# A change to a kernel

A Trainium2 kernel in Tile. Each change is traced through the code before it is run; then its result is given, and at the end why.

## The inputs

From the reference program:

~~~python
D_MODEL = 1024
BATCH = 1
SEQ = 128
DEPTH = 2
DEC_BATCH = 1
DEC_SEQ = 512
PAST_LEN = 128
GRID_W = 64
N_SSD_LAYERS = (DEPTH + 1) // 2
N_FNET_LAYERS = DEPTH // 2
SSD_HEAD_DIM = 64
SSD_HEADS = D_MODEL // SSD_HEAD_DIM
D_SSD = SSD_HEADS * SSD_HEAD_DIM
SSD_STATE = 128
SSD_GROUPS = 4
SSD_CONV = 5
SSD_CHUNK = 128
CONF_CH = D_MODEL
CONF_KERNEL = 31
FNET_GROUPS = 8
D_FF = ((8 * D_MODEL // 3 + 127) // 128) * 128
FFN_CONV = 3
N_MOD = 6
EPS = 1e-6
D_XBC = D_SSD + 2 * SSD_GROUPS * SSD_STATE
D_IN = D_SSD + D_XBC + 2 * SSD_HEADS + 2 * CONF_CH
DT_MIN = 1e-3
DT_MAX = 1e-1
kernel_name = "hybrid_ssd_conformer_fnet_prefix_step"
~~~

The reference program's inputs, by name, type and shape:

~~~text
x_prompt: float32 [1, 128, 1024]
x_sample: float32 [1, 512, 1024]
c: float32 [1, 1024]
state_ssd: float32 [1, 1, 2, 16, 64, 128]
c_ctx: float32 [1024]
w_mod: float32 [2, 1024, 6144]
b_mod: float32 [2, 6144]
g_mix: float32 [2, 1024]
g_ffn: float32 [2, 1024]
w_in: float32 [1, 1024, 5152]
ssd_conv_w: float32 [1, 5, 2048]
ssd_conv_b: float32 [1, 2048]
ssd_dt_bias: float32 [1, 2, 16]
ssd_a_log: float32 [1, 2, 16]
ssd_d: float32 [1, 16]
ssd_norm: float32 [1, 1024]
conf_conv_w: float32 [1, 31, 1024]
conf_conv_b: float32 [1, 1024]
conf_ln_g: float32 [1, 1024]
conf_ln_b: float32 [1, 1024]
w_out: float32 [1, 2048, 1024]
fnet_w: float32 [1, 1024, 1024]
fnet_b: float32 [1, 1024]
ffn_w_up: float32 [2, 1024, 5632]
ffn_conv_w: float32 [2, 3, 3, 5632]
ffn_w_down: float32 [2, 2816, 1024]
norm_f: float32 [1024]
~~~

## The kernel

This version passes the check below.

~~~python
from contextlib import ExitStack
import numpy as np
import concourse.bass as bass
import concourse.tile as tile
from concourse import mybir
F32 = mybir.dt.float32
F32R = mybir.dt.float32r
I32 = mybir.dt.int32
AF = mybir.ActivationFunctionType
ALU = mybir.AluOpType
MULT, ADD, SUB, MIN, MAX = ALU.mult, ALU.add, ALU.subtract, ALU.min, ALU.max
P = 128
D = 1024
KD = D // P
NP_, NS = 128, 512
T = NP_ + NS
D_FF = 2816
NFF = D_FF // P
GRID_W = 64
ROWS = NS // GRID_W
EPS = 1e-6
CK = 31
LOW = 2000
DTAT = 1
ZMID = 0
CPAIRS = ((0,), (1, 2), (3, 4), (5, 6), (7,))
DTAT2 = 4
SCPE = (0,)
MODAT = (13, 14, 15, 16)
LN0 = 16
UP = (18, 18, 19, 19)
CROW = 15
VMODS = {17: 2, 18: 2, 19: 2}
YMODS = (4, 4, 2, 0, 0, 0, 0, 0)
MRAW = 3
BDOWN = (2,) * 8
BUP = {1: 2, 3: 2, 5: 2, 9: 2, 15: 2}
FB = 9
FIRST = (0, NFF, 1)
CHUNKS = ((6, 0), (7, 2), (5, 2), (4, 4))
ZFIRST = 0
ZLEAD = 1
PAD = CK // 2
UW = PAD + NP_ + PAD + NS
OW = UW - PAD
SB = NP_ + PAD
COLS = ((0, NP_, 0), (NP_, NS, 1))
BASE = 192
ALL = (0, 1, T)
SEGS = ((0, 1, 320), (320, 1, 320))
RUNS = ((0, 3, P), (P, 2, P))
def size(s):
    return s[1] * s[2]
def flat(ap, s):
    return ap if s[1] == 1 else ap.rearrange("p (r w) -> p r w", w=s[2])
def tok(ap, s):
    t0, n, w = s
    return ap[:, t0:t0 + w] if n == 1 else ap[:, 0:T].rearrange("p (r w) -> p r w", w=w)[:, t0 // w::2, :]
def part(ps, s, off=0, sub=None):
    o = (512 if s[0] else 512 - size(s) if s != ALL else BASE) + off
    sub = sub or s
    return flat(ps[:, o:o + size(sub)], sub)
def pieces(s):
    t0, n, w = s
    if n > 1:
        return [((0, 1, w), 0, 0), ((2 * w, n - 1, w), w, 1)] if t0 == 0 else [(s, 0, 1)]
    out = []
    for c0, cn, j in COLS:
        lo, hi = max(t0, c0), min(t0 + w, c0 + cn)
        if lo < hi:
            out.append(((lo, 1, hi - lo), lo - t0, j))
    return out
_VEC = [
    ("g_mix", 2 * 8), ("g_ffn", 2 * 8), ("conf_ln_g", 8), ("ssd_norm", 8), ("norm_f", 8),
    ("b_mod", 2 * 48), ("ssd_conv_w", 5 * 16), ("ssd_conv_b", 16),
    ("conf_conv_w", CK * 8), ("conf_conv_b", 8), ("conf_ln_b", 8), ("fnet_b", 8),
]
NGAIN = 56
VOFF = {}
_o = 0
for _n, _c in _VEC:
    VOFF[_n] = _o
    _o += _c
NV = _o
def build(nc, A, O, dbg=None):
    with tile.TileContext(nc) as tc, ExitStack() as st:
        _body(nc, tc, st, A, O, dbg or {})
def _body(nc, tc, st, A, O, dbg):
    PS = bass.MemoryType.PSUM
    one = st.enter_context(tc.tile_pool(name="one", bufs=1))
    wp = st.enter_context(tc.tile_pool(name="wp", bufs=3))
    big = st.enter_context(tc.tile_pool(name="big", bufs=3))
    sm = st.enter_context(tc.tile_pool(name="sm", bufs=2))
    psa = st.enter_context(tc.tile_pool(name="psa", bufs=3, space=PS))
    psm_ = tc.tile_pool(name="psm", bufs=2, space=PS)
    psm = psm_.__enter__()
    dr = st.enter_context(tc.tile_pool(name="dr", bufs=1, space=bass.MemoryType.DRAM))
    V, S, G, PE = nc.vector, nc.scalar, nc.gpsimd, nc.tensor
    state = {"n": 0, "pool": None}
    def acc():
        state["n"] += 1
        pool, tag = (state["pool"], "accm") if state["pool"] and state["n"] % 4 == 0 else (psa, "acc")
        return pool.tile([P, 1024], F32, tag=tag, name=tag)
    def misc():
        return acc()[:, 0:512] if state["pool"] else psm.tile([P, 512], F32, tag="misc", name="misc")
    cond = one.tile([P, KD, 2], F32, name="cond")
    S.dma_start(cond, A["cond"])
    vec = one.tile([P, NV], F32, name="vec")
    S.dma_start(vec, A["vec"])
    con = one.tile([P, 3 * P], F32, name="con")
    S.dma_start(con, A["consts"])
    ident = con[:, 0:P]
    masks = con[:, P:3 * P].rearrange("p (d q) -> p d q", d=2)
    V.tensor_scalar_mul(vec[:, 0:NGAIN], vec[:, 0:NGAIN], -0.5 / D)
    def vc(name, i):
        return vec[:, VOFF[name] + i:VOFF[name] + i + 1]
    def vs(name, i, n):
        return vec[:, VOFF[name] + i:VOFF[name] + i + n]
    ones = one.tile([P, P], F32, name="ones")
    V.memset(ones, 1.0)
    eps = one.tile([P, 1], F32, name="eps")
    V.memset(eps, EPS)
    def big_tile(dt, name):
        return big.tile([P, KD, T], dt, tag="big", name=name)
    def mark(name):
        if "_mark" in dbg:
            dbg["_mark"](name, nc.get_next_instruction_name())
    def dump(name, ap):
        if name in dbg:
            nc.sync.dma_start(dbg[name], ap)
    def weights(src, m, k0=0, nk=KD):
        raw = wp.tile([P, nk, P], F32, tag="raw", name="raw", bufs=5)
        nc.sync.dma_start(raw, src[m][:, k0:k0 + nk, :])
        return split(raw)
    def split(raw, pool=wp, tags=("wh", "wl"), bufs=3):
        shape = list(raw.shape)
        wh = pool.tile(shape, F32R, tag=tags[0], name="wh", bufs=bufs)
        S.copy(wh, raw)
        wl = pool.tile(shape, F32R, tag=tags[1], name="wl", bufs=bufs)
        G.tensor_tensor(wl, raw, wh.bitcast(F32), op=SUB)
        return wh, wl
    def mtile_k(ps, w, act, k, n, segs=SEGS):
        (wh, wl), (ah, al) = w, act
        for p, (wt, at) in enumerate(((wh, ah), (wh, al), (wl, ah))):
            for s in segs:
                PE.matmul(part(ps, s), lhsT=wt[:, k, :], rhs=tok(at, s), start=(k == 0 and p == 0), stop=(k == n - 1 and p == 2))
    def mtile(ps, w, acts, segs=SEGS):
        for k, act in enumerate(acts):
            mtile_k(ps, w, act, k, len(acts), segs)
    def acts_of(h, l, ks=range(KD)):
        return [(h[:, k, 0:T], l[:, k, 0:T]) for k in ks]
    sc_ = one.tile([P, KD, 2], F32, name="sc_")
    S.activation(sc_, cond, AF.Silu)
    modc = [one.tile([P, 48, 2], F32, name=f"modc{l}") for l in range(2)]
    modA = [[one.tile([P, KD, 2], F32, name=f"A{l}{w}") for w in range(2)] for l in range(2)]
    def mod_tensor(pool, l, w):
        raw = pool.tile([P, KD, P], F32, tag="raw", name="mraw", bufs=MRAW if pool is not wp else 5)
        nc.sync.dma_start(raw, A["w_mod"][l][w])
        ps = misc()
        for k in range(KD):
            PE.matmul(ps[0:2, 0:P], lhsT=sc_[:, k, :], rhs=raw[:, k, :], start=(k == 0), stop=(k == KD - 1))
        mr = sm.tile([P, 384], F32, tag="sqt", name="mrow", bufs=3)[0:2, 0:P]
        S.copy(mr, ps[0:2, 0:P])
        def columns():
            pt = misc()
            PE.transpose(pt[:, 0:2], mr, ident[0:2, 0:2])
            V.tensor_scalar(modc[l][:, w, :], pt[:, 0:2], vc("b_mod", 48 * l + w), None, op0=ADD)
        return columns
    def cond_rows(pool, **kw):
        rows = [pool.tile([P, D], F32, name=f"crow{j}", **kw) for j in range(2)]
        for j in range(2):
            nc.sync.dma_start(rows[j], A["condr"][j:j + 1, :].broadcast_to([P, D]))
        return rows
    def mod_vector(raw, junk, crow, l, i):
        nc.sync.dma_start(raw, A["w_modT"][l][P * i:P * i + P, :])
        n = D // junk.shape[-1]
        m = sm.tile([P, 4], F32, tag="mm", name="mm")
        for j in range(2):
            for o in range(n):
                cs_ = slice(D // n * o, D // n * (o + 1))
                V.scalar_tensor_tensor(junk, in0=raw[:, cs_], scalar=1.0, in1=crow[j][:, cs_], op0=MULT, op1=MULT,
                                       accum_out=m[:, 2 * o + j:2 * o + j + 1])
        b = vc("b_mod", 48 * l + i)
        if n == 1:
            V.tensor_scalar(modc[l][:, i, :], m[:, 0:2], b, None, op0=ADD)
        else:
            V.scalar_tensor_tensor(modc[l][:, i, :], in0=m[:, 0:2], scalar=b, in1=m[:, 2:4], op0=ADD, op1=ADD)
    def mod_scale(l, which, gname, ks=slice(0, KD)):
        a = modA[l][which]
        k0, n = ks.start, ks.stop - ks.start
        V.scalar_tensor_tensor(a[:, ks, :], in0=modc[l][:, 24 * which + 8 + k0:24 * which + 8 + k0 + n, :], scalar=1.0,
                               in1=vs(gname, 8 * l + k0, n)[:, :, None].broadcast_to([P, n, 2]), op0=ADD, op1=MULT)
        return a
    def rsqrt_table(after):
        t = sm.tile([P, 1], F32, tag="gb", name="tab")
        S.activation(t, after, AF.Abs_reciprocal_sqrt, scale=0.0, bias=eps)
    def rstd(ps, out):
        n = out.shape[-1]
        y = sm.tile([P, 384], F32, tag="sqt", name="ry", bufs=3)[:, 0:n]
        S.activation(y, ps, AF.Abs_reciprocal_sqrt, scale=1.0 / D, bias=eps)
        V.tensor_tensor(out, y, y, op=MULT)
        V.scalar_tensor_tensor(out, in0=ps, scalar=D * EPS, in1=out, op0=ADD, op1=MULT)
        V.scalar_tensor_tensor(out, in0=out, scalar=-3.0 * D, in1=y, op0=ADD, op1=MULT)
    def square_tile(s):
        return flat(sm.tile([P, 384], F32, tag="sqt", name="sqt", bufs=3)[:, 0:size(s)], s)
    class SumSq:
        def __init__(self, bc=None):
            self.a = sm.tile([P, T], F32, tag="ssq", name="ssq", bufs=1)
            self.last = {}
            self.bc = bc or sm.tile([P, T], F32, tag="yss", name="bc", bufs=1)
        def add(self, x_ap, k, s):
            if k == 0:
                t = tok(self.a, s)
            else:
                t = square_tile(s)
            S.activation(t, tok(x_ap, s), AF.Square)
            if k == KD - 1:
                self.last[s] = t
            elif k:
                V.tensor_tensor(tok(self.a, s), tok(self.a, s), t, op=ADD)
        def finish(self, s, o):
            ps = misc()[:, 0:size(s)]
            for i, a in enumerate((tok(self.a, s), self.last[s])):
                PE.matmul(flat(ps, s), lhsT=ones, rhs=a, start=(i == 0), stop=(i == 1))
            bc = self.bc[:, o:o + size(s)]
            rstd(ps, bc)
            return bc
    def modulated(t, x, bc, a, k, s):
        for sub, o, j in pieces(s):
            V.scalar_tensor_tensor(tok(t, sub), in0=tok(x[:, k, :], sub), scalar=a[:, k, j:j + 1],
                                   in1=flat(bc[:, o:o + size(sub)], sub), op0=MULT, op1=MULT)
    def norm_split(x, bc, a, sh, k, xh, xl, s):
        t = sm.tile([P, T], F32, tag="hmt", name="hmt", bufs=2)
        modulated(t, x, bc, a, k, s)
        for sub, o, j in pieces(s):
            S.activation(tok(xh[:, k, :], sub), tok(t, sub), AF.Identity, bias=sh[:, k, j:j + 1])
            V.scalar_tensor_tensor(tok(xl[:, k, :], sub), in0=tok(t, sub), scalar=sh[:, k, j:j + 1],
                                   in1=tok(xh[:, k, :], sub).bitcast(F32), op0=ADD, op1=SUB)
    def residual(x, m, ps, gt, s):
        for sub, o, j in pieces(s):
            last = V.scalar_tensor_tensor(tok(x[:, m, :], sub), in0=part(ps, s, o, sub), scalar=gt[:, m, j:j + 1],
                                          in1=tok(x[:, m, :], sub), op0=MULT, op1=ADD)
        return last
    def product(src, k0, acts, segs, after, tiles=range(KD)):
        for m in tiles:
            ps = acc()
            mtile(ps, weights(src, m, k0, len(acts)), acts, segs)
            after(m, ps)
    def ffn_norm(l, x):
        a2, sh2 = mod_scale(l, 1, "g_ffn"), modc[l][:, 24:32, :]
        xh, xl = big_tile(F32R, "xh"), big_tile(F32R, "xl")
        def then(bc, s):
            mark(f"ffnorm{l}")
            for k in range(KD):
                norm_split(x, bc, a2, sh2, k, xh, xl, s)
        return xh, xl, then
    def by_segment(src, k0, acts, x, gt, segs, then):
        ss = SumSq()
        for i, s in enumerate(segs):
            def after(m, ps):
                residual(x, m, ps, gt, s)
                ss.add(x[:, m, :], m, s)
                if m == 0:
                    rsqrt_table(x[:, m, s[0]:s[0] + 1])
            product(src, k0, acts, (s,), after)
            then(ss.finish(s, i * size(segs[0])), s)
    def transition(src, k0, acts, x, gt, then):
        n = len(acts) // 2
        product(src, k0, acts[:n], SEGS, lambda m, ps: residual(x, m, ps, gt, ALL))
        by_segment(src, k0 + n, acts[n:], x, gt, SEGS, then)
    mark("startup")
    w_in = A["w_in"]
    xin = big_tile(F32, "xin")
    xh, xl = big_tile(F32R, "xh"), big_tile(F32R, "xl")
    acts = acts_of(xh, xl)
    sh, a1 = modc[0][:, 0:8, :], modA[0][0]
    with tc.tile_pool(name="sp", bufs=1) as sp:
        for k in range(0, KD, 2):
            nc.sync.dma_start(xin[:, k:k + 2, 0:T], A["xT"][:, k:k + 2, :])
        crow = cond_rows(sp)
        rsqrt_table(eps)
        junk = sp.tile([P, D], F32, name="junk0")
        ss = SumSq()
        for k in range(KD):
            for s in SEGS:
                ss.add(xin[:, k, :], k, s)
        bc0 = ss.bc
        for s in SEGS:
            ss.finish(s, s[0])
        for t in crow:
            S.activation(t, t, AF.Silu)
        def first_weights(src, m):
            raw = wp.tile([P, KD, src.shape[-1]], F32, tag="raw", name="raw", bufs=5)
            nc.sync.dma_start(raw, src[m])
            return split(raw, sp, (f"fh{m}", f"fl{m}"), 1)
        mods = {}
        def mod_start(k):
            if k < KD:
                mods[k] = [mod_tensor(sp, 0, w) for w in ((k, 8 + k) if k in SCPE else (k,))]
                if k not in SCPE:
                    raw = sp.tile([P, D], F32, tag="rawv", name="rawv", bufs=MRAW)
                    mod_vector(raw, junk, crow, 0, 8 + k)
        def norm_tile(k):
            if k < KD:
                for f in mods[k]:
                    f()
                mod_scale(0, 0, "g_mix", slice(k, k + 1))
                norm_split(xin, bc0, a1, sh, k, xh, xl, ALL)
        mod_start(0)
        mod_start(1)
        norm_tile(0)
        first = [(acc()[0:32, :], first_weights(A["w_dt"], 0)), (acc(), first_weights(w_in, 32)), (acc(), weights(w_in, 24))]
        for k in range(KD):
            mod_start(k + 2)
            norm_tile(k + 1)
            for ps, w in first:
                mtile_k(ps, w, acts[k], k, KD)
        pd, pg0, pa0 = (ps for ps, _ in first)
    dump("xh", xh.bitcast(F32)[:, :, 0:T])
    mx = tc.tile_pool(name="mx", bufs=1)
    mxp = mx.__enter__()
    def t640(name):
        return mxp.tile([P, T], F32, tag="t640", name=name, bufs=5)
    mark("dt")
    rows = mxp.tile([P, 80], F32, name="rows")
    S.dma_start(rows, A["rows"].broadcast_to([P, 80]))
    dtb, alog, dsk = rows[:, 0:32], rows[:, 32:64], rows[:, 64:80]
    def h640(name):
        return sm.tile([P, T], F32, tag="hmt", name=name, bufs=2)
    def s160(name):
        return mxp.tile([P, 5, 32], F32, name=name)
    dtr = h640("dtr")
    S.copy(dtr[0:32, :], pd[0:32, BASE:BASE + T])
    dt, la, acs, eacs, dte, cdec = (s160(n) for n in ("dt", "la", "acs", "eacs", "dte", "cdec"))
    nega = mxp.tile([P, 32], F32, name="nega")
    acsd = dr.tile([2, 32, T], F32, name="acsd")
    def time_steps():
        mark("dt")
        pt = misc()
        for c in range(5):
            PE.transpose(pt[:, 32 * c:32 * c + 32], dtr[0:32, P * c:P * c + P], ident[0:32, 0:32])
        dtmp = [h640("dtmp0"), h640("dtmp1")]
        x_, e_, den, r_, r2, pol = (dtmp[i // 4][:, 160 * (i % 4):160 * (i % 4) + 160].rearrange("p (c w) -> p c w", c=5) for i in range(6))
        for c in range(5):
            V.tensor_tensor(x_[:, c, :].rearrange("p (g d h) -> p g d h", g=4, d=2),
                            pt[:, 32 * c:32 * c + 32].rearrange("p (d g h) -> p g d h", d=2, g=4),
                            dtb.rearrange("p (g d h) -> p g d h", g=4, d=2), op=ADD)
        S.activation(e_, x_, AF.Abs)
        S.activation(e_, e_, AF.Exp, scale=-1.0)
        S.activation(nega, alog, AF.Exp)
        V.tensor_scalar_add(den, e_, 2.0)
        V.reciprocal(den, den)
        V.tensor_tensor(r_, e_, den, op=MULT)
        V.tensor_tensor(r2, r_, r_, op=MULT)
        V.tensor_scalar(pol, r2, 2.0 / 17, 2.0 / 15, op0=MULT, op1=ADD)
        for n in (13, 11, 9, 7, 5, 3, 1):
            V.tensor_tensor(pol, pol, r2, op=MULT)
            V.tensor_scalar_add(pol, pol, 2.0 / n)
        V.tensor_tensor(pol, pol, r_, op=MULT)
        V.scalar_tensor_tensor(dt, in0=x_, scalar=0.0, in1=pol, op0=MAX, op1=ADD)
        V.scalar_tensor_tensor(la, in0=dt, scalar=-1.0, in1=nega[:, None, :].broadcast_to([P, 5, 32]), op0=MULT, op1=MULT)
        dump("dt", dt)
    def time_steps2():
        mark("dt")
        lav = la.rearrange("p c (g d h) -> p c g d h", g=4, d=2)
        pc = misc()
        for d in range(2):
            PE.matmul(pc[:, 80 * d:80 * d + 80], lhsT=masks[:, d, :], rhs=lav[:, :, :, d, :], start=True, stop=True)
        PE.matmul(pc[:, 160:320], lhsT=ones, rhs=la.rearrange("p c w -> p (c w)"), start=True, stop=True)
        for d in range(2):
            V.tensor_copy(acs.rearrange("p c (g d h) -> p c g d h", g=4, d=2)[:, :, :, d, :],
                          pc[:, 80 * d:80 * d + 80].rearrange("p (c g h) -> p c g h", c=5, g=4))
        S.activation(eacs, acs, AF.Exp)
        S.activation(cdec, pc[:, 160:320].rearrange("p (c w) -> p c w", c=5), AF.Exp)
        V.tensor_tensor(dte, pc[:, 160:320].rearrange("p (c w) -> p c w", c=5), acs, op=SUB)
        S.activation(dte, dte, AF.Exp)
        V.tensor_tensor(dte, dte, dt, op=MULT)
        for d in range(2):
            pr = acc()
            for c in range(5):
                PE.matmul(pr[0:32, P * c:P * c + P], lhsT=la[:, c, :], rhs=masks[:, d, :], start=True, stop=True)
            ar = h640("ar")
            S.copy(ar[0:32, :], pr[0:32, 0:T])
            S.dma_start(acsd[d], ar[0:32, :])
        mark("glu")
    mark("glu")
    ut = big.tile([P, KD * UW + PAD], F32, tag="bigu", name="u", bufs=1)
    u = ut[:, PAD:PAD + KD * UW].rearrange("p (k w) -> p k w", w=UW)[:, :, 0:T]
    uv = ut[:, 0:KD * UW].rearrange("p (k w) -> p k w", w=UW)
    for o in (0, PAD + NP_):
        V.memset(uv[:, :, o:o + PAD], 0.0)
    V.memset(ut[:, KD * UW:], 0.0)
    usum = sm.tile([P, T], F32, tag="ssq", name="usum", bufs=1)
    def long_conv(pair):
        o = {i: mxp.tile([P, OW], F32, tag="lc", name="lc", bufs=2) for i in pair}
        for k in range(CK - 1):
            for i in pair:
                w, x = vc("conf_conv_w", 8 * k + i), ut[:, UW * i + k:UW * i + k + OW]
                if k == 0:
                    V.tensor_scalar(o[i], x, w, vc("conf_conv_b", i), op0=MULT, op1=ADD)
                else:
                    V.scalar_tensor_tensor(o[i], in0=x, scalar=w, in1=o[i], op0=MULT, op1=ADD)
        for b0, n, _ in COLS:
            for i in pair:
                at = PAD * (1 if b0 else 0) + b0
                V.scalar_tensor_tensor(u[:, i, b0:b0 + n], in0=ut[:, UW * i + at + CK - 1:UW * i + at + CK - 1 + n],
                                       scalar=vc("conf_conv_w", 8 * (CK - 1) + i), in1=o[i][:, at:at + n], op0=MULT, op1=ADD)
    for i in range(8):
        if i == 0:
            pg, pa = pg0, pa0
        else:
            pg = acc()
            mtile(pg, weights(w_in, 32 + i), acts)
        sg = t640("sg")
        S.activation(sg, pg[:, BASE:BASE + T], AF.Sigmoid)
        if i:
            pa = acc()
            mtile(pa, weights(w_in, 24 + i), acts)
        V.tensor_tensor(uv[:, i, PAD:PAD + NP_], pa[:, BASE:BASE + NP_], sg[:, 0:NP_], op=MULT)
        V.tensor_tensor(uv[:, i, 2 * PAD + NP_:2 * PAD + T], pa[:, BASE + NP_:BASE + T], sg[:, NP_:T], op=MULT)
        if i == DTAT:
            time_steps()
        if i == DTAT2:
            time_steps2()
    mark("conv31")
    with tc.high_priority(offset=-LOW):
        for pair in CPAIRS:
            long_conv(pair)
            done = [i for p in CPAIRS[:CPAIRS.index(pair)] for i in p]
            for i in pair:
                if len(done) == 1:
                    G.tensor_tensor(usum, u[:, done[0], :], u[:, i, :], op=ADD)
                elif done and not (pair == CPAIRS[-1] and i == pair[-1]):
                    G.tensor_tensor(usum, usum, u[:, i, :], op=ADD)
                done.append(i)
    dump("u", u[:, :, 0:T])
    mark("x")
    yT = big_tile(F32, "yT")
    yss = sm.tile([P, T], F32, tag="yss", name="yss", bufs=1)
    def gate(k):
        ps = acc()
        mtile(ps, weights(w_in, k), acts)
        S.activation(yT[:, k, :], ps[:, BASE:BASE + T], AF.Silu)
    def short_conv(m, name):
        ps = acc()
        mtile(ps, weights(w_in, KD + m), acts)
        a = t640("cv" + name)
        S.activation(a, ps[:, BASE:BASE + T], AF.Identity, scale=vc("ssd_conv_w", 2 * 16 + m), bias=vc("ssd_conv_b", m))
        for j in (0, 1, 3, 4):
            d = j - 2
            for b0, n, _ in COLS:
                lo, hi = max(0, -d), n - max(0, d)
                V.scalar_tensor_tensor(a[:, b0 + lo:b0 + hi], in0=ps[:, BASE + b0 + lo + d:BASE + b0 + hi + d],
                                       scalar=vc("ssd_conv_w", j * 16 + m), in1=a[:, b0 + lo:b0 + hi], op0=MULT, op1=ADD)
        S.activation(a, a, AF.Silu)
        return a
    def bc4(ap):
        return ap[:, :, None].broadcast_to([P, ap.shape[1], 64])
    def heads(ap):
        return ap.rearrange("p (h w) -> p h w", w=64)
    def project(g, r):
        r["xs"], r["xb"] = [], []
        def x(h):
            r["xs"].append(short_conv(2 * g + h, f"x{h}"))
        def b():
            r["bt"] = short_conv(8 + g, "b")
            for c in range(5):
                ps = misc()
                for i, s in enumerate(r["xs"] + [r["bt"]]):
                    PE.transpose(ps[:, P * i:P * i + P], s[:, P * c:P * c + P], ident)
                t = mxp.tile([P, 384], F32, tag="xb", name="xb", bufs=8)
                S.copy(t, ps[:, 0:384])
                r["xb"].append(t)
        def c():
            r["ct"] = short_conv(12 + g, "c")
        return [lambda: x(0), lambda: x(1), b, c]
    def col(t, g, c, d):
        return t[:, c, 8 * g + 4 * d:8 * g + 4 * d + 4]
    def state_step(r, g, d, c, h):
        xdd = mxp.tile([P, 256], F32, tag="xdd", name="xdd", bufs=2)
        G.tensor_tensor(heads(xdd), heads(r["xb"][c][:, 0:256]), bc4(col(dte, g, c, d)), op=MULT)
        ps = misc()
        PE.matmul(ps[:, 0:256], lhsT=r["xb"][c][:, 256:384], rhs=xdd, start=True, stop=True)
        hn = mxp.tile([P, 256], F32, tag=f"hst{d}", name="hn", bufs=(2, 5)[d])
        if h is None:
            S.copy(hn, ps[:, 0:256])
            nc.sync.dma_start(O["st"][d][:, 256 * g:256 * g + 256], hn)
        else:
            hd = mxp.tile([P, 256], F32, tag="hd", name="hd", bufs=1)
            G.tensor_tensor(heads(hd), heads(h), bc4(col(cdec, g, c, d)), op=MULT)
            V.tensor_tensor(hn, ps[:, 0:256], hd, op=ADD)
        return hn
    def states(r, g):
        for d in range(2):
            state_step(r, g, d, 0, None)
        h0 = []
        for d in range(2):
            t = mxp.tile([P, 256], F32, tag=f"hst{d}", name="h0", bufs=(2, 5)[d])
            S.dma_start(t, A["h0"][d][:, 256 * g:256 * g + 256])
            h0.append(t)
        r["hf"], r["hb"] = {1: h0[0]}, {4: h0[1]}
        for c in (4, 3, 2):
            r["hb"][c - 1] = state_step(r, g, 1, c, r["hb"][c])
    def scan_load(i):
        g, c = divmod(i, 5)
        Q[i]["e"] = []
        for d in range(2):
            pool, tag, n = (sm, "hmt", 2) if i % 3 == 2 else (mxp, "e", 4)
            e = pool.tile([P, 4, P], F32, tag=tag, name="e", bufs=n)
            EQ.dma_start(e, acsd[d:d + 1, 8 * g + 4 * d:8 * g + 4 * d + 4, P * c:P * c + P].broadcast_to([P, 4, P]))
            Q[i]["e"].append(e)
    def scan_a(r, g, c, q):
        cs_ = slice(P * c, P * c + P)
        q["xd"] = []
        for d in range(2):
            e = q["e"][d]
            for h in range(4):
                i = 8 * g + 4 * d + h
                S.activation(e[:, h, :], e[:, h, :], AF.Relu, scale=-1.0, bias=acs[:, c, i:i + 1])
            S.activation(e, e, AF.Exp, scale=-1.0)
            x = mxp.tile([P, 256], F32, tag="xd", name="xd", bufs=3)
            G.tensor_tensor(heads(x), heads(r["xb"][c][:, 0:256]), bc4(col(dt, g, c, d)), op=MULT)
            q["xd"].append(x)
        y = mxp.tile([P, 256], F32, tag="y", name="y", bufs=3)
        G.tensor_tensor(heads(y), heads(r["xb"][c][:, 0:256]), bc4(dsk[:, 4 * g:4 * g + 4]), op=MULT)
        q["y"] = y
        ps = misc()
        PE.matmul(ps[:, 0:P], lhsT=r["bt"][:, cs_], rhs=r["ct"][:, cs_], start=True, stop=True)
        cm = mxp.tile([P, 2, P], F32, tag="cm", name="cm", bufs=2)
        V.tensor_tensor(cm, ps[:, None, 0:P].broadcast_to([P, 2, P]), masks, op=MULT)
        q["cm"] = cm
    def scan_b(r, g, c, q):
        cs_ = slice(P * c, P * c + P)
        for d in range(2):
            last = V.tensor_tensor(q["e"][d], q["e"][d], q["cm"][:, d:d + 1, :].broadcast_to([P, 4, P]), op=MULT)
        ps = q["ps"] = misc()
        y = q["y"]
        for h in range(4):
            hs = slice(64 * h, 64 * h + 64)
            for d in range(2):
                PE.matmul(ps[:, P + 64 * h:P + 64 * h + 64], lhsT=q["e"][d][:, h, :], rhs=q["xd"][d][:, hs], start=(d == 0), stop=(d == 1))
        if c:
            po = misc()
            for d, hp in ((0, r["hf"][c]), (1, r["hb"][c])):
                PE.matmul(po[:, 256 * d:256 * d + 256], lhsT=r["ct"][:, cs_], rhs=hp, start=True, stop=True)
            t1 = q["t1"] = mxp.tile([P, 512], F32, tag="t1", name="t1", bufs=1)
            V.tensor_tensor(heads(t1), heads(po[:, 0:512]), bc4(eacs[:, c, 8 * g:8 * g + 8]), op=MULT)
            G.tensor_tensor(y, y, t1[:, 0:256], op=ADD)
            G.tensor_tensor(y, y, t1[:, 256:512], op=ADD)
            if c < 4:
                r["hf"][c + 1] = state_step(r, g, 0, c, r["hf"][c])
        return last
    def scan_c(r, g, c, q):
        cs_ = slice(P * c, P * c + P)
        ps, y = q["ps"], q["y"]
        V.tensor_tensor(y, ps[:, P:P + 256], y, op=ADD)
        for h in range(2):
            PE.transpose(ps[:, 384 * h:384 * h + P], y[:, P * h:P * h + P], ident)
        for h in range(2):
            k = 2 * g + h
            V.tensor_tensor(yT[:, k, cs_], ps[:, 384 * h:384 * h + P], yT[:, k, cs_], op=MULT)
        if g == 3:
            ynorm(c)
        elif c == 4:
            for h in range(2):
                k = 2 * g + h
                if k == 0:
                    S.activation(yss, yT[:, k, :], AF.Square)
                else:
                    for s in SEGS:
                        t = square_tile(s)
                        S.activation(t, tok(yT[:, k, :], s), AF.Square)
                        G.tensor_tensor(tok(yss, s), tok(yss, s), t, op=ADD)
    def ynorm(c):
        mark("ynorm")
        cs_ = slice(P * c, P * c + P)
        sq = sm.tile([P, 384], F32, tag="sqt", name="ysq", bufs=3)[:, 0:2 * P]
        S.activation(sq.rearrange("p (k t) -> p k t", k=2), yT[:, 6:8, cs_], AF.Square)
        ps = misc()
        for i, a in enumerate((yss[:, cs_], sq[:, 0:P], sq[:, P:2 * P])):
            PE.matmul(ps[:, 0:P], lhsT=ones, rhs=a, start=(i == 0), stop=(i == 2))
        rstd(ps[:, 0:P], yss[:, cs_])
    for k in range(ZFIRST):
        gate(k)
    mark("proj0")
    R = [{} for _ in range(4)]
    for f in project(0, R[0]):
        f()
    for k in range(ZFIRST, ZFIRST + ZMID):
        gate(k)
    fillers = [[] for _ in range(20)]
    for k in range(ZFIRST + ZMID, KD):
        fillers[max(0, 5 * (k // 2) - ZLEAD + 2 * (k % 2))].append(lambda k=k: gate(k))
    for g in range(1, 4):
        for n, f in enumerate(project(g, R[g])):
            fillers[5 * g - 5 + n].append(f)
    todo0 = list(range(16, 48))
    def mods():
        for f in [mod_tensor(wp, 0, todo0.pop(0)) for _ in range(2)]:
            f()
    L = {}
    def ln_mean():
        mark("ln")
        ps = acc()
        for s in SEGS:
            for i, a in enumerate((usum, u[:, CPAIRS[-1][-1], :])):
                PE.matmul(part(ps, s), lhsT=ones, rhs=tok(a, s), start=(i == 0), stop=(i == 1))
        L["mu"] = ps[:, BASE:BASE + T]
        L["ss"] = SumSq(mxp.tile([P, OW], F32, tag="lc", name="lnbc", bufs=2)[:, 0:T])
    def ln_center(i):
        mark("ln")
        V.scalar_tensor_tensor(u[:, i, :], in0=L["mu"], scalar=-1.0 / D, in1=u[:, i, :], op0=MULT, op1=ADD)
        for s in SEGS:
            L["ss"].add(u[:, i, :], i, s)
    def ln_rstd():
        mark("ln")
        for s in SEGS:
            L["ss"].finish(s, s[0])
    def ln_apply(i):
        mark("ln")
        if i == 0:
            L["h"], L["l"] = big_tile(F32R, "uh"), big_tile(F32R, "ul")
        t = t640("lnt")
        V.tensor_tensor(t, u[:, i, 0:T], L["ss"].bc, op=MULT)
        S.activation(t, t, AF.Silu, scale=vc("conf_ln_g", i), bias=vc("conf_ln_b", i))
        S.copy(L["h"][:, i, :], t)
        G.tensor_tensor(L["l"][:, i, :], t, L["h"][:, i, :].bitcast(F32), op=SUB)
        if i == KD - 1:
            x = L["x"] = big.tile([P, KD, T], F32, tag="bigu", name="x", bufs=1)
            for k in range(KD):
                nc.sync.dma_start(x[:, k, 0:T], A["xT"][:, k, :])
    gt = modc[0][:, 16:24, :]
    def u_product(m):
        mark("wout")
        product(A["w_out"], KD, acts_of(L["h"], L["l"]), SEGS, lambda m, ps: residual(L["x"], m, ps, gt, ALL), (m, m + 1))
    def mod_rows():
        L["crow"] = cond_rows(wp, tag="raw", bufs=5)
        for t in L["crow"]:
            S.activation(t, t, AF.Silu)
    fillers[CROW].append(mod_rows)
    for i in MODAT:
        fillers[i].append(mods)
    fillers[LN0].append(ln_mean)
    fillers[LN0] += [lambda i=i: ln_center(i) for i in range(KD)]
    fillers[LN0 + 1].append(ln_rstd)
    fillers[LN0 + 1] += [lambda i=i: ln_apply(i) for i in range(KD)]
    for i in range(4):
        fillers[UP[i]].append(lambda i=i: u_product(2 * i))
    Q = [{} for _ in range(20)]
    EQ = nc.sync
    for i in range(-2, 21):
        mark(f"scan{i}")
        if i + 2 < 20:
            scan_load(i + 2)
        if 0 <= i + 1 < 20:
            g, c = divmod(i + 1, 5)
            if c == 0:
                states(R[g], g)
            scan_a(R[g], g, c, Q[i + 1])
        if 0 <= i < 20:
            mark(f"fill{i}")
            for f in fillers[i]:
                f()
            mark(f"scan{i}")
            g, c = divmod(i, 5)
            ins = scan_b(R[g], g, c, Q[i])
            with tc.issue_after(ins.ins):
                for _ in range(VMODS.get(i, 0)):
                    raw = wp.tile([P, D], F32, tag="raw", name="raw", bufs=5)
                    mod_vector(raw, t640("junk")[:, 0:512], L["crow"], 0, todo0.pop(0))
        if 0 <= i - 1 < 20:
            g, c = divmod(i - 1, 5)
            scan_c(R[g], g, c, Q[i - 1])
    dump("ytok", yT)
    mx.__exit__(None, None, None)
    psm_.__exit__(None, None, None)
    state["pool"] = st.enter_context(tc.tile_pool(name="psn", bufs=1, space=PS))
    yp_ = tc.tile_pool(name="yp", bufs=1)
    yp = yp_.__enter__()
    x = L["x"]
    mark("y")
    yh = yp.tile([P, KD, T], F32R, name="yh")
    yl = yp.tile([P, KD, T], F32R, name="yl")
    for k in range(KD):
        V.scalar_tensor_tensor(yT[:, k, :], in0=yT[:, k, :], scalar=vc("ssd_norm", k), in1=yss, op0=MULT, op1=MULT)
        S.copy(yh[:, k, :], yT[:, k, :])
        G.tensor_tensor(yl[:, k, :], yT[:, k, :], yh[:, k, :].bitcast(F32), op=SUB)
    dump("yh", yh.bitcast(F32)[:, :, 0:T])
    mark("wout")
    mm = yp.tile([P, 4, D], F32, name="mm0")
    def after_y(m, ps):
        with tc.issue_after(residual(x, m, ps, gt, ALL).ins):
            for _ in range(min(YMODS[m], len(todo0))):
                w = todo0.pop(0)
                mod_vector(mm[:, 1 + w % 3, :], mm[:, 0, :], L["crow"], 0, w)
    product(A["w_out"], 0, acts_of(yh, yl)[:4], SEGS, after_y)
    xh, xl, then = ffn_norm(0, x)
    by_segment(A["w_out"], 4, acts_of(yh, yl)[4:], x, gt, SEGS, then)
    dump("x1", x[:, :, 0:T])
    yp_.__exit__(None, None, None)
    def ffn(l, x, xh, xl, background, segs, then):
        mark(f"ffn{l}")
        acts = acts_of(xh, xl)
        wup, wdn = A["ffn_w_up"][l], A["ffn_w_down"][l]
        gt = modc[l][:, 40:48, :]
        with tc.tile_pool(name=f"ff{l}", bufs=1) as fp:
            cw = fp.tile([P, 9 * 44], F32, name="cw")
            S.dma_start(cw, A["ffn_conv_w"][l])
            def conv(ps, m):
                a = fp.tile([P, T], F32, tag="cv", name="cva", bufs=4)
                def w(r, c):
                    i = (3 * r + c) * 44 + m
                    return cw[:, i:i + 1]
                S.mul(a, ps[:, BASE:BASE + T], w(1, 1))
                for c in (0, 2):
                    d = c - 1
                    lo, hi = max(0, -d), NP_ - max(0, d)
                    V.scalar_tensor_tensor(a[:, lo:hi], in0=ps[:, BASE + lo + d:BASE + hi + d], scalar=w(1, c),
                                           in1=a[:, lo:hi], op0=MULT, op1=ADD)
                av = a[:, NP_:T].rearrange("p (r c) -> p r c", c=GRID_W)
                pv = ps[:, BASE + NP_:BASE + T].rearrange("p (r c) -> p r c", c=GRID_W)
                for r in range(3):
                    for c in range(3):
                        if r == 1 and c == 1:
                            continue
                        dr_, dc = r - 1, c - 1
                        r0, r1 = max(0, -dr_), ROWS - max(0, dr_)
                        c0, c1 = max(0, -dc), GRID_W - max(0, dc)
                        last = V.scalar_tensor_tensor(av[:, r0:r1, c0:c1], in0=pv[:, r0 + dr_:r1 + dr_, c0 + dc:c1 + dc],
                                               scalar=w(r, c), in1=av[:, r0:r1, c0:c1], op0=MULT, op1=ADD)
                return a, last
            ps0 = {}
            def first_up():
                w = [weights(wup, b) for b in FIRST]
                ps0.update((b, acc()) for b in FIRST)
                for k in range(KD):
                    for b, w_ in zip(FIRST, w):
                        mtile_k(ps0[b], w_, acts[k], k, KD, SEGS[:1])
                for b, w_ in zip(FIRST, w):
                    mtile(ps0[b], w_, acts, SEGS[1:])
            def up(j):
                cv = []
                for b in (j, NFF + j):
                    ps = ps0.get(b)
                    if ps is None:
                        ps = acc()
                        mtile(ps, weights(wup, b), acts)
                    c, last = conv(ps, b)
                    cv.append(c)
                S.activation(cv[1], cv[1], AF.Silu)
                G.tensor_tensor(cv[0], cv[0], cv[1], op=MULT)
                h_ = fp.tile([P, T], F32R, tag="fh", name="fh", bufs=FB)
                l_ = fp.tile([P, T], F32R, tag="fl", name="fl", bufs=FB)
                S.copy(h_, cv[0])
                G.tensor_tensor(l_, cv[0], h_.bitcast(F32), op=SUB)
                background(last, BUP.get(j, 0))
                return h_, l_
            def after(m, ps):
                background(residual(x, m, ps, gt, ALL), BDOWN[m])
            first_up()
            pend = None
            k0 = 0
            for n, at in CHUNKS:
                us = []
                for i in range(n):
                    us.append(up(k0 + i))
                    if i + 1 == at and pend:
                        product(wdn, *pend, SEGS, after)
                pend = (k0, us)
                k0 += n
            by_segment(wdn, *pend, x, gt, segs, then)
    mark("modl1")
    mm = big_tile(F32, "mm1").rearrange("p k t -> p (k t)").rearrange("p (i d) -> p i d", d=D)
    crow = [mm[:, j, :] for j in range(2)]
    for j in range(2):
        nc.sync.dma_start(crow[j], A["condr"][j:j + 1, :].broadcast_to([P, D]))
        S.activation(crow[j], crow[j], AF.Silu)
    todo = [(0, i) for i in todo0] + [(1, i) for i in range(48)]
    def background(ins, n):
        with tc.issue_after(ins.ins):
            for l, i in [todo.pop(0) for _ in range(min(n, len(todo)))]:
                mod_vector(mm[:, 3 + i % 2, :], mm[:, 2, :], crow, l, i)
    A3, sh1, gt1 = modA[1][0], modc[1][:, 0:8, :], modc[1][:, 16:24, :]
    H = NS // 2
    F = {}
    sh2x = one.tile([P, KD], F32, name="sh2x")
    def fourier_norm(bc, s):
        mark("fnorm")
        if s == RUNS[0]:
            mod_scale(1, 0, "g_mix")
            V.tensor_scalar_mul(sh2x, sh1[:, :, 1], 2.0)
            F["h"], F["l"] = big_tile(F32R, "fxh"), big_tile(F32R, "fxl")
        runs, pair = pieces(s)[:-1], pieces(s)[-1]
        (ta, n, w), o, j = pair
        for k in range(KD):
            t = sm.tile([P, T], F32, tag="hmt", name="hmt", bufs=2)
            modulated(t, x, bc, A3, k, s)
            xh, xl = F["h"][:, k, 0:T], F["l"][:, k, 0:T]
            for sub, o, j in runs:
                S.activation(tok(xh, sub), tok(t, sub), AF.Identity, bias=sh1[:, k, j:j + 1])
                V.scalar_tensor_tensor(tok(xl, sub), in0=tok(t, sub), scalar=sh1[:, k, j:j + 1],
                                       in1=tok(xh, sub).bitcast(F32), op0=ADD, op1=SUB)
            f = sm.tile([P, 384], F32, tag="sqt", name="f", bufs=3)[:, 0:2 * P].rearrange("p (s t) -> p s t", s=2)
            lo, hi = t[:, ta:ta + w], t[:, ta + 2 * w:ta + 3 * w]
            V.scalar_tensor_tensor(f[:, 0, :], in0=lo, scalar=sh2x[:, k:k + 1], in1=hi, op0=ADD, op1=ADD)
            V.tensor_tensor(f[:, 1, :], lo, hi, op=SUB)
            fh, fl = tok(xh, pair[0]), tok(xl, pair[0])
            S.copy(fh, f)
            G.tensor_tensor(fl, f, fh.bitcast(F32), op=SUB)
    ffn(0, x, xh, xl, background, RUNS, fourier_norm)
    assert not todo
    dump("x2", x[:, :, 0:T])
    mark("fnorm")
    with tc.tile_pool(name="fn", bufs=1) as fn:
        def table(name, n):
            th, tl = (fn.tile([P, n], F32R, name=name + v) for v in "hl")
            for o in range(0, n, 1024):
                cs_ = slice(o, min(n, o + 1024))
                raw = wp.tile([P, cs_.stop - o], F32, tag="raw", name=name, bufs=5)
                S.dma_start(raw, A[name][:, cs_])
                S.copy(th[:, cs_], raw)
                G.tensor_tensor(tl[:, cs_], raw, th[:, cs_].bitcast(F32), op=SUB)
            return th, tl
        d1h, d1l = table("dft1", 256)
        dsh, dsl = table("dfts", 2048)
        dp = fn.tile([P, 256], F32, name="dp")
        S.dma_start(dp, A["dftp"])
        xh, xl = F["h"], F["l"]
        mark("dft")
        gb = fn.tile([P, KD, 2], F32, name="gb")
        V.tensor_tensor(gb, gt1, vs("fnet_b", 0, KD)[:, :, None].broadcast_to([P, KD, 2]), op=MULT)
        vp = fn.tile([P, KD, 256], F32, name="vp")
        for g in range(KD):
            ps = misc()[:, 0:256]
            for p, (at, tt) in enumerate(((xh, d1h), (xl, d1h), (xh, d1l))):
                PE.matmul(ps, lhsT=at[:, g, 0:P], rhs=tt, start=(p == 0), stop=(p == 2))
            S.copy(vp[:, g, :], ps)
        fh, fl = big_tile(F32R, "fh"), fn.tile([P, KD, T], F32R, name="fl")
        tv = [t.rearrange("p (o t s k) -> p o t s k", o=2, t=2, s=2) for t in (dsh, dsl)]
        B = [{} for _ in range(KD)]
        def channels(g, half):
            if half:
                B[g]["ps"] = acc()
            ps = B[g]["ps"]
            for o in range(2):
                src = slice(P * (1 + half + 2 * o), P * (2 + half + 2 * o))
                for p, (at, tt) in enumerate(((xh, d1h), (xl, d1h), (xh, d1l))):
                    PE.matmul(ps[:, 512 * half + 256 * o:512 * half + 256 * o + 256], lhsT=at[:, g, src], rhs=tt, start=(p == 0), stop=(p == 2))
            if not half:
                vh = B[g]["h"] = wp.tile([P, 4, 256], F32R, tag="wh", name="vh", bufs=3)
                vl = B[g]["l"] = wp.tile([P, 4, 256], F32R, tag="wl", name="vl", bufs=3)
                pv = ps.rearrange("p (c n) -> p c n", n=256)
                S.copy(vh, pv)
                V.tensor_tensor(vl, pv, vh.bitcast(F32), op=SUB)
        def tokens(g):
            vh, vl = B[g]["h"], B[g]["l"]
            ps = acc()
            for s in range(2):
                PE.matmul(ps[:, 0:P], lhsT=vp[:, g, P * s:P * s + P], rhs=dp[:, P * s:P * s + P], start=(s == 0), stop=(s == 1))
            for o in range(2):
                n = 0
                for t in range(2):
                    for s in range(2):
                        for vt, tt in ((vh, tv[0]), (vl, tv[0]), (vh, tv[1])):
                            PE.matmul(ps[:, 512 + H * o:512 + H * o + H], lhsT=vt[:, 2 * t + o, P * s:P * s + P], rhs=tt[:, o, t, s, :],
                                      start=(n == 0), stop=(n == 11))
                            n += 1
            S.copy(fh[:, g, 0:NP_], ps[:, 0:P])
            V.tensor_tensor(fl[:, g, 0:NP_], ps[:, 0:P], fh[:, g, 0:NP_].bitcast(F32), op=SUB)
            po = ps[:, 512:1024].rearrange("p (o m) -> p o m", o=2)
            hv = fh[:, g, NP_:T].rearrange("p (m o) -> p o m", o=2)
            lv = fl[:, g, NP_:T].rearrange("p (m o) -> p o m", o=2)
            S.copy(hv, po)
            V.tensor_tensor(lv, po, hv.bitcast(F32), op=SUB)
        channels(0, 1)
        channels(1, 1)
        channels(0, 0)
        channels(1, 0)
        for g in range(KD):
            tokens(g)
            for c0, cn, j in COLS:
                G.tensor_scalar(x[:, g, c0:c0 + cn], x[:, g, c0:c0 + cn], gb[:, g, j:j + 1], None, op0=ADD)
            if g + 2 < KD:
                channels(g + 2, 1)
                channels(g + 2, 0)
        dump("fh", fh.bitcast(F32)[:, :, 0:T])
        mark("fnetw")
        xh, xl, then = ffn_norm(1, x)
        transition(A["fnet_w"], 0, acts_of(fh, fl), x, gt1, then)
    dump("x3", x[:, :, 0:T])
    def final(bc, s):
        mark("final")
        for k in range(KD):
            V.scalar_tensor_tensor(tok(x[:, k, :], s), in0=tok(x[:, k, :], s), scalar=vc("norm_f", k), in1=bc, op0=MULT, op1=MULT)
            nc.sync.dma_start(O["yT"][:, k, s[0]:s[0] + s[2]], tok(x[:, k, :], s))
    ffn(1, x, xh, xl, lambda *a: None, SEGS, final)
def _cols(a):
    a = np.asarray(a)
    r = a.reshape(-1, a.shape[-1] // P, P)
    return r.transpose(2, 0, 1).reshape(P, -1)
def _tiles(w):
    *n, r, c = w.shape
    w = w.reshape(*n, r // P, P, c // P, P)
    return np.moveaxis(w, (-2, -3, -4), (-4, -3, -2))
def _tables():
    i = np.arange(P)
    up = (i[:, None] <= i[None, :]).astype(np.float64)
    consts = np.concatenate([np.eye(P), up, up.T], 1)
    def cs(n, rows, cols, sign, norm):
        ang = 2 * np.pi * (np.outer(rows, cols) % n) / n
        return np.cos(ang) * norm, sign * np.sin(ang) * norm
    dft1 = np.concatenate(cs(P, i, i, 1, 1.0), 1)
    dftp = np.concatenate(cs(NP_, i, i, -1, 1 / np.sqrt(NP_ * P)), 1)
    l = np.arange(NS // 2)
    both = [np.stack(cs(NS, l, 2 * l + o, -1, 1 / np.sqrt(NS * P))) for o in range(2)]
    dfts = np.stack(both).reshape(2, 2, 2, P, NS // 2).transpose(3, 0, 2, 1, 4).reshape(P, -1)
    return {k: np.ascontiguousarray(v, dtype=np.float32) for k, v in
            (("consts", consts), ("dft1", dft1), ("dftp", dftp), ("dfts", dfts))}
def host_arrays(inputs):
    a = {k: np.asarray(v) for k, v in inputs.items()}
    x = np.concatenate([a["x_prompt"][0], a["x_sample"][0]], 0)
    out = {
        "xT": x.reshape(T, KD, P).transpose(2, 1, 0),
        "cond": np.stack([a["c_ctx"].reshape(KD, P), a["c"].reshape(KD, P)], 0).transpose(2, 1, 0),
        "h0": a["state_ssd"].reshape(2, D, P).transpose(0, 2, 1),
        "vec": np.concatenate([_cols(a[n]) for n, _ in _VEC], 1),
    }
    order = lambda t: t.reshape(2, 4, 4).transpose(1, 0, 2).reshape(32)
    out["rows"] = np.concatenate([order(a["ssd_dt_bias"][0]), order(a["ssd_a_log"][0]), a["ssd_d"][0]])[None, :]
    out["condr"] = np.concatenate([a["c_ctx"].reshape(1, D), a["c"].reshape(1, D)], 0)
    out["w_mod"] = _tiles(a["w_mod"])
    out["w_modT"] = a["w_mod"].transpose(0, 2, 1)
    out["ffn_conv_w"] = np.stack([_cols(t) for t in a["ffn_conv_w"]])
    w = a["w_in"][0]
    out["w_in"] = _tiles(np.concatenate([w[:, :3 * D], w[:, 3 * D + 32:]], 1))
    out["w_dt"] = w[:, 3 * D:3 * D + 32].reshape(1, KD, P, 32).transpose(0, 2, 1, 3)
    out["w_out"], out["fnet_w"] = _tiles(a["w_out"][0]), _tiles(a["fnet_w"][0])
    out["ffn_w_up"], out["ffn_w_down"] = _tiles(a["ffn_w_up"]), _tiles(a["ffn_w_down"])
    out.update(_tables())
    return {k: np.ascontiguousarray(v) for k, v in out.items()}
def kernel(**inputs):
    import concourse.bacc as _bacc
    from concourse.bass_utils import run_bass_kernel_spmd as _run
    nc = _bacc.Bacc("TRN2", target_bir_lowering=False, num_devices=1)
    arrays = host_arrays(inputs)
    A = {k: nc.dram_tensor("in_" + k, v.shape, F32, kind="ExternalInput").ap() for k, v in arrays.items()}
    O = {"yT": nc.dram_tensor("yT", (P, KD, T), F32, kind="ExternalOutput").ap(),
         "st": nc.dram_tensor("st", (2, P, D), F32, kind="ExternalOutput").ap()}
    build(nc, A, O)
    r = _run(nc, [{"in_" + k: v for k, v in arrays.items()}], core_ids=[0])
    y = r.results[0]["yT"].transpose(2, 1, 0).reshape(T, D)
    s = r.results[0]["st"].transpose(0, 2, 1).reshape(1, 1, 2, 16, 64, 128)
    return (np.ascontiguousarray(y[None, :NP_]), np.ascontiguousarray(y[None, NP_:]), np.ascontiguousarray(s))
~~~

## The check

Each version is built for the chip and then run in the instruction-level simulator with its race detector on. The run must end, and the outputs must be finite and agree with the reference within bounds. A version can fail by a data race, a semaphore race, a deadlock, NaN or inf, wrong values, a read of memory that it has not written, or a refusal by the build. The simulator fills memory that was never written with NaN and refuses most reads of bytes that still belong to an earlier tile. Tile gives a tile its slot at its first write; tiles of one tag take their slots in the order in which the code first writes them, while other ready work may be reordered; a deadlock over slots is found when the kernel is built.

## Change 1, to the kernel above

~~~diff
--- before.py
+++ after.py
@@ -33,8 +33,9 @@
 VMODS = {17: 2, 18: 2, 19: 2}
 YMODS = (4, 4, 2, 0, 0, 0, 0, 0)
 MRAW = 3
-BDOWN = (2,) * 8
-BUP = {1: 2, 3: 2, 5: 2, 9: 2, 15: 2}
+MODS0 = ({1: 2, 3: 2, 5: 2, 9: 2}, ((2,) * 8, (2,) * 8, (0,) * 8))
+MODS1 = ({j: 1 for j in range(8)}, ((0,) * 8,) * 3)
+MODSF = (1,) * 8
 FB = 9
 FIRST = (0, NFF, 1)
 CHUNKS = ((6, 0), (7, 2), (5, 2), (4, 4))
@@ -247,10 +248,12 @@
             mtile(ps, weights(src, m, k0, len(acts)), acts, segs)
             after(m, ps)
     def ffn_norm(l, x):
-        a2, sh2 = mod_scale(l, 1, "g_ffn"), modc[l][:, 24:32, :]
+        a2, sh2 = modA[l][1], modc[l][:, 24:32, :]
         xh, xl = big_tile(F32R, "xh"), big_tile(F32R, "xl")
         def then(bc, s):
             mark(f"ffnorm{l}")
+            if s[0] == 0:
+                mod_scale(l, 1, "g_ffn")
             for k in range(KD):
                 norm_split(x, bc, a2, sh2, k, xh, xl, s)
         return xh, xl, then
@@ -264,9 +267,9 @@
                     rsqrt_table(x[:, m, s[0]:s[0] + 1])
             product(src, k0, acts, (s,), after)
             then(ss.finish(s, i * size(segs[0])), s)
-    def transition(src, k0, acts, x, gt, then):
+    def transition(src, k0, acts, x, after, gt, then):
         n = len(acts) // 2
-        product(src, k0, acts[:n], SEGS, lambda m, ps: residual(x, m, ps, gt, ALL))
+        product(src, k0, acts[:n], SEGS, after)
         by_segment(src, k0 + n, acts[n:], x, gt, SEGS, then)
     mark("startup")
     w_in = A["w_in"]
@@ -698,8 +701,10 @@
     by_segment(A["w_out"], 4, acts_of(yh, yl)[4:], x, gt, SEGS, then)
     dump("x1", x[:, :, 0:T])
     yp_.__exit__(None, None, None)
-    def ffn(l, x, xh, xl, background, segs, then):
+    def ffn(l, x, xh, xl, mods, segs, then):
         mark(f"ffn{l}")
+        background = big_background()
+        mods_up, mods_down = mods
         acts = acts_of(xh, xl)
         wup, wdn = A["ffn_w_up"][l], A["ffn_w_down"][l]
         gt = modc[l][:, 40:48, :]
@@ -753,33 +758,37 @@
                 l_ = fp.tile([P, T], F32R, tag="fl", name="fl", bufs=FB)
                 S.copy(h_, cv[0])
                 G.tensor_tensor(l_, cv[0], h_.bitcast(F32), op=SUB)
-                background(last, BUP.get(j, 0))
+                background(last, mods_up.get(j, 0))
                 return h_, l_
-            def after(m, ps):
-                background(residual(x, m, ps, gt, ALL), BDOWN[m])
+            def after(n, m, ps):
+                background(residual(x, m, ps, gt, ALL), mods_down[n][m])
             first_up()
             pend = None
             k0 = 0
-            for n, at in CHUNKS:
+            for c, (n, at) in enumerate(CHUNKS):
                 us = []
                 for i in range(n):
                     us.append(up(k0 + i))
                     if i + 1 == at and pend:
-                        product(wdn, *pend, SEGS, after)
+                        product(wdn, *pend, SEGS, lambda m, ps: after(c - 1, m, ps))
                 pend = (k0, us)
                 k0 += n
             by_segment(wdn, *pend, x, gt, segs, then)
-    mark("modl1")
-    mm = big_tile(F32, "mm1").rearrange("p k t -> p (k t)").rearrange("p (i d) -> p i d", d=D)
-    crow = [mm[:, j, :] for j in range(2)]
-    for j in range(2):
-        nc.sync.dma_start(crow[j], A["condr"][j:j + 1, :].broadcast_to([P, D]))
-        S.activation(crow[j], crow[j], AF.Silu)
     todo = [(0, i) for i in todo0] + [(1, i) for i in range(48)]
-    def background(ins, n):
-        with tc.issue_after(ins.ins):
-            for l, i in [todo.pop(0) for _ in range(min(n, len(todo)))]:
-                mod_vector(mm[:, 3 + i % 2, :], mm[:, 2, :], crow, l, i)
+    class Background:
+        def __init__(self, rows, junk, raws):
+            self.crow, self.junk, self.raws, self.n = rows, junk, raws, 0
+            for j in range(2):
+                nc.sync.dma_start(rows[j], A["condr"][j:j + 1, :].broadcast_to([P, D]))
+                S.activation(rows[j], rows[j], AF.Silu)
+        def __call__(self, ins, n):
+            with tc.issue_after(ins.ins):
+                for l, i in [todo.pop(0) for _ in range(min(n, len(todo)))]:
+                    mod_vector(self.raws(), self.junk, self.crow, l, i)
+    def big_background():
+        mm = big_tile(F32, "mm").rearrange("p k t -> p (k t)").rearrange("p (i d) -> p i d", d=D)
+        n = iter(range(100))
+        return Background([mm[:, j, :] for j in range(2)], mm[:, 2, :], lambda: mm[:, 3 + next(n) % 2, :])
     A3, sh1, gt1 = modA[1][0], modc[1][:, 0:8, :], modc[1][:, 16:24, :]
     H = NS // 2
     F = {}
@@ -807,8 +816,7 @@
             fh, fl = tok(xh, pair[0]), tok(xl, pair[0])
             S.copy(fh, f)
             G.tensor_tensor(fl, f, fh.bitcast(F32), op=SUB)
-    ffn(0, x, xh, xl, background, RUNS, fourier_norm)
-    assert not todo
+    ffn(0, x, xh, xl, MODS0, RUNS, fourier_norm)
     dump("x2", x[:, :, 0:T])
     mark("fnorm")
     with tc.tile_pool(name="fn", bufs=1) as fn:
@@ -827,6 +835,8 @@
         S.dma_start(dp, A["dftp"])
         xh, xl = F["h"], F["l"]
         mark("dft")
+        junk = fn.tile([P, 512], F32, name="junk")
+        background = Background([fn.tile([P, D], F32, name=f"fcrow{j}") for j in range(2)], junk, lambda: wp.tile([P, D], F32, tag="raw", name="raw", bufs=5))
         gb = fn.tile([P, KD, 2], F32, name="gb")
         V.tensor_tensor(gb, gt1, vs("fnet_b", 0, KD)[:, :, None].broadcast_to([P, KD, 2]), op=MULT)
         vp = fn.tile([P, KD, 256], F32, name="vp")
@@ -878,22 +888,25 @@
         channels(1, 0)
         for g in range(KD):
             tokens(g)
-            for c0, cn, j in COLS:
-                G.tensor_scalar(x[:, g, c0:c0 + cn], x[:, g, c0:c0 + cn], gb[:, g, j:j + 1], None, op0=ADD)
             if g + 2 < KD:
                 channels(g + 2, 1)
                 channels(g + 2, 0)
         dump("fh", fh.bitcast(F32)[:, :, 0:T])
         mark("fnetw")
         xh, xl, then = ffn_norm(1, x)
-        transition(A["fnet_w"], 0, acts_of(fh, fl), x, gt1, then)
+        def after(m, ps):
+            background(residual(x, m, ps, gt1, ALL), MODSF[m])
+            for c0, cn, j in COLS:
+                S.activation(x[:, m, c0:c0 + cn], x[:, m, c0:c0 + cn], AF.Identity, bias=gb[:, m, j:j + 1])
+        transition(A["fnet_w"], 0, acts_of(fh, fl), x, after, gt1, then)
     dump("x3", x[:, :, 0:T])
     def final(bc, s):
         mark("final")
         for k in range(KD):
             V.scalar_tensor_tensor(tok(x[:, k, :], s), in0=tok(x[:, k, :], s), scalar=vc("norm_f", k), in1=bc, op0=MULT, op1=MULT)
             nc.sync.dma_start(O["yT"][:, k, s[0]:s[0] + s[2]], tok(x[:, k, :], s))
-    ffn(1, x, xh, xl, lambda *a: None, SEGS, final)
+    ffn(1, x, xh, xl, MODS1, SEGS, final)
+    assert not todo
 def _cols(a):
     a = np.asarray(a)
     r = a.reshape(-1, a.shape[-1] // P, P)
~~~

### Trace

1. The diff, in order.
 - Constants: `BDOWN`/`BUP` become `MODS0`, `MODS1`, `MODSF`.
 - `ffn_norm`: takes `modA[l][1]` directly and moves `mod_scale(l, 1, "g_ffn")` into `then`, when `s[0] == 0`.
 - `transition`: gains an `after` parameter for its first product.
 - `ffn`: parameter `mods`, a local `background = big_background()`, and a chunk index `c` passed as `c - 1`.
 - `Background` class: rows, junk and raw buffers come in as arguments. `big_background` takes one tile of tag `big` per ffn call.
 - `assert not todo` moves to the end.
 - `fn` pool: new `junk` [P,512] and `fcrow0/1` [P,1024]; raws come from `wp` tag `raw`.
 - The gated bias add leaves GpSimd before the product and becomes a ScalarE Identity after `residual`.

2. Do the counts empty `todo`? `todo0` starts with 16..47, 32 entries. `MODAT` takes 4×2 = 8 (16..23), `VMODS` takes 6 (24..29), and `YMODS` takes 4+4+2 = 10 (30..39). That leaves 40..47, so `todo` holds 8+48 = 56. Layer 0 ups take 2×4 = 8 and the downs 16+16+0 = 32, giving 40. `MODSF` takes 8 and `MODS1` takes 8. The sum is 56, and the assert holds.

3. Are layer 0's gates 40..47 written before the down residuals? The j=1,3,5 ups pop 40..45. `CHUNKS` (6,0) never fires a product, since `i + 1 == 0` cannot occur. Chunk (7,2) fires after j=7. Then m=0 uses gate 40, and its background pops 46 and 47. Gates 46 and 47 are first read at m=6 and m=7, later in the code. The order is right.

4. Index `c - 1`: products fire at c=1, 2, 3, so `mods_down[0..2]` are used, each of 8 entries. The lambda is called inside the same iteration, and `c` inside `up` and `conv` is local to those functions. Nothing is out of range.

5. Is layer 1's modulation ready for `fourier_norm`? Product 0 pops two for 46, 47 and then 14 for (1,0..13). j=9 pops (1,14), (1,15). Product 1 pops (1,16..31). `mod_scale(1, 0, ...)` reads 8..15, `sh1` reads 0..7, and `gt1`, read by `gb`, is 16..23. All are written before in the code.

6. Does `mod_scale` of layer 1 read columns 32..39 before they exist? In the old place it would, because those are now `MODSF` work. It now runs in `then` for `SEGS[0] = (0, 1, 320)`, after the first product of `transition` has called `after` for m=0..7 and popped (1,32..39). `sh2` is 24..31, done in layer 0's product 1. For layer 0, 32..39 came from `YMODS`. `SEGS[1]` starts at 320 and reuses the same `a2`. Each value is written before its first read.

7. Layer 1 gates 40..47: `MODS1` pops one at each j=0..7, and the first product comes after `up(7)`. Residual m=0 reads gate 40 after that. Closed.

8. Slots of tag `big`, three of them. ffn 0 holds xh, xl, mm. `fourier_norm` writes fxh and fxl after the last `up` has read xh and xl. mm's slot is free by then too: mm's last mod job was in product 1. fh takes the slot that fxh and fxl leave. Then xh and xl of layer 1 take the slots of fxh and fxl, last read by `channels`. The second mm takes fh's slot. Does this deadlock? fh is last read by the `transition` matmuls of `SEGS[1]`, whose weight DMAs stand earlier on the sync queue than mm's row DMAs. The wait points only backwards. mm holds 5×1024 = 5120 = KD·T elements, so rows 0,1, junk 2 and raws 3,4 are disjoint.

9. The `wp` raws in the fnet product. Each is [P,1024], 4096 bytes, the same as a weight raw, in five slots. Its reader is a VectorE op that `issue_after` puts behind residual m, and residual m needs only weights already requested. The DMA is on another engine than the residual and gets no edge. Later weights wait only on earlier readers, so no cycle forms.

10. `mod_vector` with `junk` of 512: `n = 2`. Partial sums go to columns 0,1 and 2,3, and the second branch adds both and the bias. In the mm case `n = 1`. Both paths fill `modc[l][:, i, :]`. `fcrow` is loaded and passed through Silu in `Background.__init__`, before its first reader.

11. Space in bytes per partition.
 - `one`: about 5344.
 - `wp`: 20480+12288+12288 = 45056.
 - `big`: 61440+21504 = 82944.
 - `sm`: 4608+64+64+2560+2560+5120 = 14976.
 - `fn`: 2048+16384+1024+64+8192+20480 = 48192, plus the new 8192+2048 = 10240.

 The total is 206752. The Trainium skill's SBUF page gives about 208 KiB usable, 212992 bytes. It fits with about 6 KiB left. The `ff` pools do not change.

12. The bias. `x + gt·b + gt·W` becomes residual first and then `AF.Identity` with `bias=gb[:, m, j:j + 1]`. This runs only in the first product, once per m and column group, so it is not doubled by `by_segment`. The ScalarE page gives `out = func(scale * in + bias)` with a per-partition pointer bias, which is legal for fp32 SBUF. The in-place read and write is ordered behind the VectorE residual by Tile's tracking of x, and `by_segment`'s later residual follows it. `COLS` covers 0..127 and 128..639.

13. Names. `Background`, `big_background` and `todo` are bound before the first `ffn` call. Rebinding `junk` and `background` in the body comes after the startup closures have finished, and `ffn` uses its own local. The `transition` call gives `x, after, gt1, then` in the signature's order. `residual` returns `last`, so `.ins` exists. No PSUM tile is added, so the rotation of `acc()` is unchanged.

14. Weighing. No fault was found. The riskiest new access is the late read of `modc[1]` columns 32..39 by `mod_scale(1, 1, ...)`. It is closed by the `if s[0] == 0:` call inside `then`, after the eight `MODSF` jobs. The next is the `fn` pool's growth, which fits by the sum in step 11. The forecast is that the version builds and agrees with the reference.

Verdict before the run: it passes the check (chance of passing: 93 in 100).

### Result

The version passed the check.

## Why change 1 passed

A near version read memory that it had not written, or went out of bounds:

~~~text
RuntimeError: Attempt to read data for sbuf tensor modc1_89 (id: 13) accessed memory that's uninitialized
~~~

From that version to this one:

~~~diff
--- before.py
+++ after.py
@@ -35,5 +35,5 @@
 MRAW = 3
 MODS0 = ({1: 2, 3: 2, 5: 2, 9: 2}, ((2,) * 8, (2,) * 8, (0,) * 8))
-MODS1 = ({}, ((1,) * 8, (0,) * 8, (0,) * 8))
+MODS1 = ({j: 1 for j in range(8)}, ((0,) * 8,) * 3)
 MODSF = (1,) * 8
 FB = 9
~~~

The easiest place to break is the supply of `modc[1]` columns 40..47, the gates that `ffn` reads as `gt = modc[l][:, 40:48, :]`. In `after`, the expression `background(residual(x, m, ps, gt, ALL), mods_down[n][m])` traces the residual first and the modulation jobs second, so a job hung on residual m cannot supply gate m.

The passing line `MODS1 = ({j: 1 for j in range(8)}, ((0,) * 8,) * 3)` pops one entry in each of `up(0)` to `up(7)`. By then `todo` holds exactly (1, 40) to (1, 47). `CHUNKS` fires the first down product after `up(7)`, so all eight columns are written before residual m=0.

The near version had `MODS1 = ({}, ((1,) * 8, (0,) * 8, (0,) * 8))`: no job in the ups, and one after each residual of the first down product. Residual 0 then reads column 40 before any write to it. The message names `modc1_89` as uninitialized. It does not name the reader, so residual m=0 is the likely one.

The rule comes from the code and the message: Tile orders a read after the writes traced before it, and a write traced later gives it no data. The same danger for columns 32..39 is closed by moving `mod_scale(l, 1, "g_ffn")` into `then`, after the `MODSF` jobs.

On a chip. No chip run of this version is shown, and a pass in the simulator leaves that open.

The trace in hindsight. The forecast was right. Step 7 decided it: one pop at each j=0..7, the first product after `up(7)`, and gate 40 first read after that. This is exactly where the near version failed. Steps 2, 3, 5 and 6 supply the counts beneath it: 56 entries, 40 taken in layer 0, 8 by `MODSF`, 8 by `MODS1`. Step 14 ranked columns 32..39 as the riskiest access, while the near run broke on the layer 1 modulation tile, likely at column 40, which step 7 had closed. The byte total of 206752 in step 11 recounts. The pass settles the open doubts on space, the `big` and `raw` slots and the final assert.

To carry over. When modulation jobs are moved to later points of a shared work list, pop the list by hand and check that each column is written before the code line that first reads it. A job attached after a residual cannot feed that same residual.
